# A change to a kernel

A Trainium2 kernel in Tile. Each change is traced through the code before it is run; then its result is given, and at the end why.

## The inputs

From the reference program:

~~~python
D_MODEL = 1024
BATCH = 1
SEQ = 256
DEPTH = 2
RW_HEADS = 8
RW_HEAD_DIM = 64
RW_WIDTH = RW_HEADS * RW_HEAD_DIM
RW_DECAY_LORA = 64
RW_AAA_LORA = 64
RW_VRES_LORA = 32
RW_GATE_LORA = 160
RW_SPLITS = (RW_WIDTH, RW_WIDTH, RW_WIDTH, RW_DECAY_LORA, RW_AAA_LORA, RW_GATE_LORA)
RW_COLS = 3 * RW_WIDTH + RW_DECAY_LORA + RW_AAA_LORA + RW_GATE_LORA
GN_EPS = 64e-5
SSD_HEADS = 16
SSD_HEAD_DIM = 64
SSD_WIDTH = SSD_HEADS * SSD_HEAD_DIM
SSD_GROUPS = 4
SSD_STATE = 128
SSD_CONV = 4
SSD_CHUNK = 128
SSD_XBC = SSD_WIDTH + 2 * SSD_GROUPS * SSD_STATE
SSD_SPLITS = (SSD_WIDTH, SSD_XBC, SSD_HEADS)
SSD_COLS = SSD_WIDTH + SSD_XBC + SSD_HEADS
FOX_HEADS = 8
FOX_HEAD_DIM = 64
FOX_WIDTH = FOX_HEADS * FOX_HEAD_DIM
FOX_BLOCK = 128
FOX_SPLITS = (FOX_WIDTH, FOX_WIDTH, FOX_WIDTH, FOX_HEADS)
FOX_COLS = 3 * FOX_WIDTH + FOX_HEADS
N_BRANCH = 3
GATE_COLS = N_BRANCH * D_MODEL
IN_SPLITS = (RW_COLS, SSD_COLS, FOX_COLS, GATE_COLS)
FFN_DENSE = 2816
N_EXPERTS = 8
TOP_K = 2
~~~

The reference program's inputs, by name, type and shape:

~~~text
x: float32 [1, 256, 1024]
c: float32 [1, 1024]
ada_w: float32 [2, 1024, 6144]
ada_b: float32 [2, 6144]
norm_mix: float32 [2, 1024]
norm_ffn: float32 [2, 1024]
w_in: float32 [2, 1024, 9528]
rw_mu: float32 [2, 1824]
rw_w0: float32 [2, 512]
rw_w_up: float32 [2, 64, 512]
rw_a0: float32 [2, 512]
rw_a_up: float32 [2, 64, 512]
rw_g_up: float32 [2, 160, 512]
rw_k_k: float32 [2, 512]
rw_k_a: float32 [2, 512]
rw_r_k: float32 [2, 8, 64]
rw_lnx_w: float32 [2, 512]
rw_lnx_b: float32 [2, 512]
rw_v0: float32 [1, 512]
rw_v_down: float32 [1, 1024, 32]
rw_v_up: float32 [1, 32, 512]
ssd_conv_w: float32 [2, 4, 2048]
ssd_conv_b: float32 [2, 2048]
ssd_dt_bias: float32 [2, 16]
ssd_a_log: float32 [2, 16]
ssd_d: float32 [2, 16]
ssd_norm: float32 [2, 1024]
fox_f_bias: float32 [2, 8]
fox_q_gain: float32 [2, 64]
fox_k_gain: float32 [2, 64]
gate_b: float32 [2, 3072]
proj_rw: float32 [2, 512, 1024]
proj_ssd: float32 [2, 1024, 1024]
proj_fox: float32 [2, 512, 1024]
w_out: float32 [2, 1024, 1024]
ffn_w_gu: float32 [1, 1024, 5632]
ffn_w_down: float32 [1, 2816, 1024]
moe_router: float32 [1, 1024, 8]
moe_w_gu: float32 [1, 8, 1024, 7168]
moe_w_down: float32 [1, 8, 3584, 1024]
~~~

## The kernel

This version passes the check below. Parts that the changes do not touch are left out, as marked.

~~~python
import math
from contextlib import ExitStack
import concourse.bass as bass
import concourse.tile as tile
from concourse import mybir
from concourse._compat import with_exitstack
F32 = mybir.dt.float32
F32R = mybir.dt.float32r
BF16 = mybir.dt.bfloat16
I32 = mybir.dt.int32
U8 = mybir.dt.uint8
AF = mybir.ActivationFunctionType
ALU = mybir.AluOpType
AX = mybir.AxisListType.X
PSUM = bass.MemoryType.PSUM
P = 128
T = 256
D = 1024
KD = D // P
EPS = 1e-6
GN_EPS = 64e-5
KAPPA = 0.5 * math.exp(-0.5)
RW = 512
SSD_OFF = 1824
XBC_OFF = SSD_OFF + 1024
FOX_OFF = XBC_OFF + 2048
FOX_W = 1560
GATE_OFF = FOX_OFF + FOX_W
FFN = 2816
EXPERTS = 8
FFE = 3584
ATANH_TERMS = 8
NSPLIT = 4
NUNIT = 16
NSSD = 7
@with_exitstack
def trunk(
    ctx: ExitStack, tc: tile.TileContext,
    x, c, ada_w, ada_b, norm_mix, norm_ffn, w_in, rw_mu, rw_w0, rw_w_up, rw_a0, rw_a_up,
    rw_g_up, rw_k_k, rw_k_a, rw_r_k, rw_lnx_w, rw_lnx_b, rw_v0, rw_v_down, rw_v_up,
    ssd_conv_w, ssd_conv_b, ssd_dt_bias, ssd_a_log, ssd_d, ssd_norm,
    fox_f_bias, fox_q_gain, fox_k_gain, gate_b, proj_rw, proj_ssd, proj_fox, w_out,
    ffn_w_gu, ffn_w_down, moe_router, moe_w_gu, moe_w_down, out, dbg=None, stop=None,
):
    nc = tc.nc
    pe, act, dve, pool = nc.tensor, nc.scalar, nc.vector, nc.gpsimd
    cst = ctx.enter_context(tc.tile_pool(name="cst", bufs=1))
    per = ctx.enter_context(tc.tile_pool(name="per", bufs=1))
    psum = ctx.enter_context(tc.tile_pool(name="psum", bufs=1, space=PSUM))
    serial = [0]
    def nm(s):
        serial[0] += 1
        return f"{s}_{serial[0]}"
    def dump(name, ap):
        if dbg and name in dbg:
            nc.sync.dma_start(dbg[name], ap if ap.dtype == F32 else ap.bitcast(F32))
    def const(name, shape, dtype=F32):
        return cst.tile(shape, dtype, name=name, tag=name)
    def keep(tag, shape, dtype=F32, bufs=1):
        return per.tile(shape, dtype, name=nm(tag), tag=tag, bufs=bufs)
    def small(cols, key="", bufs=4):
        return per.tile([P, cols], F32, name=nm("sm"), tag=f"sm{key}{cols}", bufs=bufs)
    def dbank():
        return psum.tile([P, 512], F32, name=nm("pd"), tag="pd", bufs=2)
    def mbank():
        return psum.tile([P, 512], F32, name=nm("pm"), tag="pm", bufs=4)
    def sbank():
        return psum.tile([P, 512], F32, name=nm("ps"), tag="ps", bufs=2)
    ident = const("ident", [P, P])
    pool.memset(ident, 0.0)
    pool.affine_select(out=ident, in_=ident, compare_op=ALU.not_equal, fill=1.0, base=0,
                       pattern=[[-1, P]], channel_multiplier=1)
    ones = const("ones", [P, P])
    pool.memset(ones, 1.0)
    mhalf = const("mhalf", [P, 64])
    pool.memset(mhalf, -0.5)
    wstack = ctx.enter_context(ExitStack())
    stage = [wstack.enter_context(tc.tile_pool(name="wts", bufs=1)), 3, NSPLIT, 512]
    def mm(o, lhsT, rhs, start=True, stop=True):
        pe.matmul(o, lhsT, rhs, start=start, stop=stop)
    def mm3(o, a, b, start, stop):
        mm(o, a[0], b[0], start, False)
        mm(o, a[0], b[1], False, False)
        mm(o, a[1], b[0], False, stop)
    def transpose(o, i, n=P):
        pe.transpose(o, i, ident[:n, :n])
    def rsq(dst, src):
        pool.tensor_tensor(dst, src, mhalf[:src.shape[0], :src.shape[1]], op=ALU.pow)
    def raw_piece(k, w):
        raw = stage[0].tile([P, 2048], F32, name=nm("raw"), tag="raw", bufs=stage[1])
        return raw[:, :k * w].rearrange("p (k w) -> p k w", k=k)
    def load_raw(src, k, w):
        v = raw_piece(k, w)
        nc.sync.dma_start(v, src)
        return v
    def split_part(raw):
        k, w = raw.shape[1:]
        hi, lo = [stage[0].tile([P, stage[3]], F32R, name=nm(n), tag=n, bufs=stage[2])[:, :k * w].rearrange("p (k w) -> p k w", k=k)
                  for n in ("hi", "lo")]
        act.activation(hi, raw, AF.Copy)
        dve.tensor_sub(lo, raw, hi.bitcast(F32))
        return hi, lo
    def rows(src, r0, n, w0, w):
        return src[r0:r0 + n, w0:w0 + w].rearrange("(k p) w -> p k w", p=P)
    class Scope:
        def __init__(self, name, stack):
            self.pool = stack.enter_context(tc.tile_pool(name=name, bufs=1))
        def __call__(self, tag, shape, dtype=F32, bufs=1):
            return self.pool.tile(shape, dtype, name=nm(tag), tag=tag, bufs=bufs)
    def unit(mx, a, b, dtype=F32):
        return mx("u", [P, a, b], dtype, bufs=NUNIT)
    xr = keep("xr", [P, 2, D])
# ... lines 113 to 131 left out
    def mod_put(l, part, half, ps):
        o = part * 8 + half * 4
        return dve.tensor_tensor(mods[l][part][:, half * 4:half * 4 + 4], ps, adab[l][:, o:o + 4], op=ALU.add)
    mod_raw, mod_late = [], []
    def mod_load(sc, deep):
        l, part, half = mod_queue.pop(0)
        c0 = part * D + half * 512
        raws = []
        for k0 in range(0, KD, 1 if deep else 2):
            if deep:
                raw = sc("u", [P, 1, 512], bufs=NUNIT)
            else:
                raw = sc("araw", [P, 2, 512], bufs=2)
            nc.gpsimd.dma_start(raw, rows(ada_w[l], k0 * P, raw.shape[1] * P, c0, 512))
            raws += [raw[:, i, :] for i in range(raw.shape[1])]
        mod_raw.append((raws, (l, part, half)))
    def mod_add(sc, raws, key):
        for kt, raw in enumerate(raws):
            if kt == 0:
                acc = sc("u", [P, 512], bufs=NUNIT) if sc is mx else sc("macc", [P, 512], bufs=2)
                dve.tensor_scalar_mul(acc, raw, silc[:, kt:kt + 1])
            else:
                dve.scalar_tensor_tensor(acc, raw, silc[:, kt:kt + 1], acc, op0=ALU.mult, op1=ALU.add)
        mod_late.append((acc, *key))
    def mod_finish():
        if mod_late:
            acc, l, part, half = mod_late.pop(0)
            ps = dbank()
            for j in range(4):
                mm(ps[:, j:j + 1], acc[:, j * P:(j + 1) * P], ones[:, 0:1])
            mod_put(l, part, half, ps[:, 0:4])
    def mod_half_pe(mx, l, part, half):
        ps = mbank()
        for kg in range(2):
            raw = load_raw(rows(ada_w[l], kg * 512, 512, part * D + half * 512, 512), 4, 512)
            for q in range(4):
                mm(ps[32 * q:32 * q + 32, :], silc[:, 4 * kg + q:4 * kg + q + 1].broadcast_to([P, 32]), raw[:, q, :], kg == 0, kg == 1)
        acc = mx("u", [P, 512], bufs=NUNIT)
        act.activation(acc, ps, AF.Copy, scale=1.0 / 32)
        ps = dbank()
        for j in range(4):
            mm(ps[:, j:j + 1], acc[:, j * P:(j + 1) * P], ones[:, 0:1])
        return mod_put(l, part, half, ps[:, 0:4])
    stack = ExitStack()
    mx = Scope("mix0", stack)
# ... lines 177 to 181 left out
    NMIX, NFFN, SNORM, CONVB, GATEB, QG, KG = 47, 55, 63, 71, 87, 111, 112
    CONVW = 0
    def load_params(l):
        queues = [nc.scalar, nc.gpsimd] if l == 0 else [nc.gpsimd]
        def dm(o, i):
            queues.append(queues.pop(0))
            queues[-1].dma_start(o, i)
        pr = keep("h32", [P, P], bufs=2)
        pool.memset(pr, 0.0)
        def put(at, vec, n):
            dm(pr[at:at + n, :], vec.rearrange("(r f) -> r f", f=P))
# ... lines 193 to 198 left out
        dm(pr[RK:RK + 4, :], rw_r_k[l].rearrange("(j h) f -> j (h f)", h=2))
        put(LNW, rw_lnx_w[l], 4)
        put(LNB, rw_lnx_b[l], 4)
        if l > 0:
            put(V0, rw_v0[l - 1], 4)
        put(NMIX, norm_mix[l], 8)
        put(NFFN, norm_ffn[l], 8)
        put(SNORM, ssd_norm[l], 8)
        put(CONVB, ssd_conv_b[l], 16)
        put(GATEB, gate_b[l], 24)
        for h in range(2):
            dm(pr[QG:QG + 1, h * 64:h * 64 + 64], fox_q_gain[l:l + 1, :])
            dm(pr[KG:KG + 1, h * 64:h * 64 + 64], fox_k_gain[l:l + 1, :])
        pb = keep("h32", [P, P], bufs=2)
        pool.memset(pb, 0.0)
        dm(pb[CONVW:CONVW + 64, :], ssd_conv_w[l].rearrange("k (r f) -> (k r) f", f=P))
        pp = keep("pp", [P, P])
        pph = keep("pph", [P, P])
        pq = keep("pq", [P, P])
        pqh = keep("pqh", [P, P])
        ps = mbank()
        transpose(ps[:, 0:P], pr)
        transpose(ps[:, P:2 * P], pb)
        act.activation(pp, ps[:, 0:P], AF.Copy)
        act.activation(pq, ps[:, P:2 * P], AF.Copy)
        dve.tensor_scalar_mul(pph, pp, 0.5)
        dve.tensor_scalar_mul(pqh, pq, 0.5)
        omu = keep("omu", [P, 15])
        dve.tensor_scalar(omu, pp[:, MU:MU + 15], -1.0, 1.0, op0=ALU.mult, op1=ALU.add)
        c2 = keep("c2", [P, 4])
        dve.tensor_scalar(c2, pph[:, KA:KA + 4], -1.0, 1.0, op0=ALU.mult, op1=ALU.add)
        hrow = keep("hrow", [P, 56])
        dm(hrow[:, 0:16], ssd_dt_bias[l].partition_broadcast(P))
        dm(hrow[:, 16:24], fox_f_bias[l].partition_broadcast(P))
        dm(hrow[:, 24:40], ssd_a_log[l].partition_broadcast(P))
        dm(hrow[:, 40:56], ssd_d[l].partition_broadcast(P))
        aneg = keep("aneg", [P, 16])
        act.activation(aneg, hrow[:, 24:40], AF.Exp)
        dve.tensor_scalar_mul(aneg, aneg, -1.0)
        dcol = keep("dcol", [P, 8])
        dv = hrow[:, 40:56].rearrange("p (j h) -> p j h", h=2)
        for h in range(2):
            dve.tensor_copy(dcol[h * 64:h * 64 + 64, :], dv[h * 64:h * 64 + 64, :, h])
        qg = keep("qg", [P, 2])
        pool.memset(qg, 1.0)
        dve.tensor_scalar(qg[0:64, 0:1], pp[0:64, QG:QG + 1], 0.125, None, op0=ALU.mult)
        dve.tensor_copy(qg[0:64, 1:2], pp[0:64, KG:KG + 1])
        return dict(pp=pp, pph=pph, pq=pq, pqh=pqh, omu=omu, c2=c2, hrow=hrow, aneg=aneg, dcol=dcol, qg=qg)
    def load_lora(l):
        wau = keep("wau", [P, RW])
        nc.gpsimd.dma_start(wau[0:64, :], rw_w_up[l])
        nc.gpsimd.dma_start(wau[64:128, :], rw_a_up[l])
        gu0 = keep("gu0", [P, RW])
        nc.gpsimd.dma_start(gu0, rw_g_up[l, 0:128, :])
        gu1 = keep("gu1", [32, RW])
        nc.gpsimd.dma_start(gu1, rw_g_up[l, 128:160, :])
        return wau, gu0, gu1
    mod_queue = [(l, p, h) for l, parts in ((0, (2, 4, 3, 5)), (1, (1, 0, 2, 4, 3, 5))) for p in parts for h in range(2)]
    def mod_next(sc, deep=False):
        mod_finish()
        if deep and mod_raw:
            mod_add(sc, *mod_raw.pop(0))
        if mod_queue:
            mod_load(sc, deep)
        if not deep and mod_raw:
            mod_add(sc, *mod_raw.pop(0))
    def mod_flush(sc):
        while mod_raw:
            mod_add(sc, *mod_raw.pop(0))
        while mod_late:
            mod_finish()
    def mod_row(dgs, l, part, scale, row):
        for half in range(2):
            dg = dgs()
            m = mods[l][part][:, half * 4:half * 4 + 4]
            dve.tensor_tensor(dg, ident.unsqueeze(1).broadcast_to([P, 4, P]), m.unsqueeze(2).broadcast_to([P, 4, P]), op=ALU.mult)
            ps = dbank()
            mm(ps, ones, dg.rearrange("p a b -> p (a b)"))
            act.activation(row[half], ps, AF.Copy, scale=scale)
    def mod_affine(l, p_scale, p_shift, gain):
        a = keep(f"ma{p_scale}", [P, KD])
        dve.scalar_tensor_tensor(a, mods[l][p_scale], 1.0, gain, op0=ALU.add, op1=ALU.mult)
        return a, mods[l][p_shift]
    def xnorm(xn):
        ss = small(2)
        for t in range(2):
            act.activation(xn[:, t, :], xr[:, t, :], AF.Square, accum_out=ss[:, t:t + 1])
        dve.tensor_scalar(ss, ss, 1.0 / D, EPS, op0=ALU.mult, op1=ALU.add)
        rs = small(2)
        rsq(rs, ss)
        for t in range(2):
            dve.tensor_scalar_mul(xn[:, t, :], xr[:, t, :], rs[:, t:t + 1])
        return xn
    def affine_split(ps, a, b, hi, lo):
        w = ps.shape[-1]
        h32 = keep("h32", [P, T], bufs=2)[:, :w]
        dve.tensor_scalar(h32, ps, a, b, op0=ALU.mult, op1=ALU.add)
        act.activation(hi, h32, AF.Copy)
        dve.tensor_sub(lo, h32, hi.bitcast(F32))
    def norm_cols(aff, xn):
        xnorm(xn)
        for k2 in range(KD // 2):
            ps = mbank()
            for k in range(2):
                for t in range(2):
                    transpose(ps[:, k * T + t * P:k * T + (t + 1) * P], xn[:, t, (2 * k2 + k) * P:(2 * k2 + k + 1) * P])
            for k in range(2):
                kt = 2 * k2 + k
                affine_split(ps[:, k * T:(k + 1) * T], aff[0][:, kt:kt + 1], aff[1][:, kt:kt + 1], hh[:, kt, :], hl[:, kt, :])
    def accumulate(o, raw, y):
        kin, w = raw.shape[1:]
        step = min(kin, stage[3] // w)
        for k0 in range(0, kin, step):
            hi, lo = split_part(raw[:, k0:k0 + step, :])
            for k in range(step):
                kt = k0 + k
                mm3(o, (hi[:, k, :], lo[:, k, :]), (y[0][:, kt, :], y[1][:, kt, :]), kt == 0, kt == kin - 1)
    def stationary(raw, n, evac):
        ps = dbank()
        for q in range(0, n, P):
            m = min(P, n - q)
            o = ps[:m, q * 2:q * 2 + T]
            accumulate(o, raw[:, :, q:q + m], (hh, hl))
            evac(q // P, o)
    def project_cols(wsrc, c0, n, evac):
        for p0 in range(0, n, 256):
            w = min(256, n - p0)
            stationary(load_raw(rows(wsrc, 0, D, c0 + p0, w), KD, w), w, lambda i, ps: evac(p0 // P + i, ps))
    def project_rows(wsrc, c0, y):
        raw = load_raw(rows(wsrc, 0, D, c0, 256), KD, 256)
        ps = [dbank()[:, :256], sbank()[:, :256]]
        for kg in range(4):
            hi, lo = split_part(raw[:, 2 * kg:2 * kg + 2, :])
            for t in range(2):
                tb = slice(t * P, (t + 1) * P)
                for k in range(2):
                    kt = 2 * kg + k
                    mm3(ps[t], (y[0][:, kt, tb], y[1][:, kt, tb]), (hi[:, k, :], lo[:, k, :]), kt == 0, kt == KD - 1)
        return ps
    def split(src, hi, lo):
        act.activation(hi, src, AF.Copy)
        dve.tensor_sub(lo, src, hi.bitcast(F32))
# ... lines 341 to 363 left out
    def pair(a, b):
        return keep(a, [P, KD, T], F32R), keep(b, [P, KD, T], F32R)
    def hblock(hb):
        return slice(hb * 64, hb * 64 + 64)
# ... lines 368 to 385 left out
        def shift(dst, ps, i):
            m = ps.shape[0]
            act.activation(dst, ps, AF.Copy, scale=omu[:m, i:i + 1])
            dve.scalar_tensor_tensor(dst[:, 1:T], ps[:, 0:T - 1], pp[:m, MU + i:MU + i + 1], dst[:, 1:T], op0=ALU.mult, op1=ALU.add)
# ... lines 390 to 404 left out
    def rwkv_half(mx, l, prm, lora, jp, shift, wa, gl, vd, vup, y):
        pp, pph, c2 = prm["pp"], prm["pph"], prm["c2"]
        wau, gu0, gu1 = lora
        J = range(2)
        u = lambda: unit(mx, 2, T)
        col = lambda a, base, jj: a[:, base + 2 * jp + jj:base + 2 * jp + jj + 1]
        k, r = u(), u()
# ... lines 412 to 432 left out
        L = u()
# ... lines 434 to 459 left out
        rsq(rs, ss)
        rx = unit(mx, 2, 256)
        dve.tensor_copy(rx.rearrange("p t (h f) -> p (t h) f", f=64), rs.unsqueeze(2).broadcast_to([P, 8, 64]))
        ps = mbank().rearrange("p (j t) -> p j t", j=2)
# ... lines 464 to 482 left out
        for jj in J:
            dve.scalar_tensor_tensor(rk[:, jj, :], r[:, jj, :], col(pp, RK, jj), kn[:, jj, :], op0=ALU.mult, op1=ALU.mult)
        vrow, brow = unit(mx, 2, 256), unit(mx, 2, 256)
        ps = mbank().rearrange("p (c f) -> p c f", c=2)
        for ch in range(2):
# ... lines 488 to 495 left out
        s0 = mx("s0", [P, 2, 64])
        yrow = unit(mx, 2, 256)
        bc4 = lambda a: a.unsqueeze(1).broadcast_to([P, 4, P])
        heads = [(q // 2, hblock(q % 2), slice(q * 64, q * 64 + 64)) for q in range(4)]
# ... lines 500 to 507 left out
                    ps = mbank()
                    hp = hblock(hb)
                    for jj in J:
                        mm(ps[:, jj * 256:jj * 256 + 256], src[hp, jj, cs], ar[jj][hp, ch, :, :])
                    dve.copy_predicated(dst.rearrange("p (j b) m t -> p j b (m t)", b=2)[:, :, hb],
                                        mmask.rearrange("p m t -> p (m t)").unsqueeze(1).broadcast_to([P, 2, 2 * P]),
                                        ps.rearrange("p (q m) -> p q m", q=2))
            mbs.append(mats[:, 0])
            mks.append(mats[:, 1])
        for ch in range(2):
            tm, um = unit(mx, 4, P), unit(mx, 4, P)
            tms.append(tm)
            ums.append(um)
            pool.tensor_copy(tm, bc4(ident))
            pool.tensor_copy(um, bc4(ident))
            dve.copy_predicated(um, bc4(ztmask[0]), mbs[ch][:, :, 0, :])
            py = four()
            for q in range(4):
                transpose(py[:, q, :], mbs[ch][:, q, 0, :])
            dve.copy_predicated(tm, bc4(zmask[0]), py)
        for lv in range(1, 6):
            yas = []
            for ch in range(2):
                py = four()
                for q in range(4):
                    mm(py[:, q, :], mbs[ch][:, q, 0, :], tms[ch][:, q, :])
                yas.append(unit(mx, 4, P))
                act.activation(yas[ch], py, AF.Copy)
            for ch in range(2):
                pz = four()
                for q in range(4):
                    mm(pz[:, q, :], ums[ch][:, q, :], yas[ch][:, q, :])
                dve.copy_predicated(tms[ch], bc4(zmask[lv]), pz)
            for ch in range(2):
                pz = four()
                for q in range(4):
                    transpose(pz[:, q, :], tms[ch][:, q, :])
                act.activation(ums[ch], pz, AF.Copy)
        h0, h1 = slice(0, 64), slice(64, 128)
        for ch in range(2):
            py = mbank()[:, :256].rearrange("p (q t) -> p q t", q=4)
            for q in range(4):
                mm(py[h1, q, :], mbs[ch][:, q, 0, h1], tms[ch][:, q, h0])
            ya = unit(mx, 4, 64)
            act.activation(ya[h1], py[h1], AF.Copy)
            pz = mbank()[:, :256].rearrange("p (q t) -> p q t", q=4)
            for q in range(4):
                mm(pz[h0, q, :], ya[h1, q, :], ums[ch][h1, q, h1])
            act.activation(ums[ch][h0, :, h1], pz[h0], AF.Copy)
        for ch in range(2):
            mb, mk, um = mbs[ch], mks[ch], ums[ch]
            pb = [mbank().rearrange("p (q f) -> p q f", f=64) for _ in range(2)]
            halves = lambda a, i: a.rearrange("p (j b) f -> p j b f", b=2)[:, :, i]
            for q, (jj, hp, f) in enumerate(heads):
                o = pb[q % 2][:, jj, :]
                mm(o, mk[:, q, 0, :], vrow[:, ch, f], True, ch == 0)
                if ch == 1:
                    mm(o, ar[jj][hp, 1, 0, :], s0[hp, jj, :], False, True)
            rr = mx("rr", [P, 4, 64])
            for hb in range(2):
                act.activation(halves(rr, hb), pb[hb][:, 0:2, :], AF.Copy)
            psa = mbank().rearrange("p (q f) -> p q f", f=64)
            for q in range(4):
                mm(psa[:, q, :], um[:, q, :], rr[:, q, :])
            sa = mx("sa", [P, 4, 64])
            act.activation(sa, psa[:, 0:4, :], AF.Copy)
            for q, (jj, hp, f) in enumerate(heads):
                o = pb[q % 2][:, 2 + jj, :]
                mm(o, mb[:, q, 1, :], sa[:, q, :], True, False)
                mm(o, mk[:, q, 1, :], vrow[:, ch, f], False, ch == 0)
                if ch == 1:
                    mm(o, ar[jj][hp, 1, 1, :], s0[hp, jj, :], False, True)
            for hb in range(2):
                act.activation(halves(yrow[:, ch, :].rearrange("p (q f) -> p q f", f=64), hb), pb[hb][:, 2:4, :], AF.Copy)
            if ch == 0:
                pst = mbank().rearrange("p (q f) -> p q f", f=64)
                for q, (jj, hp, f) in enumerate(heads):
                    mm(pst[hp, jj, :], brow[:, 0, f], sa[:, q, :], True, False)
                    mm(pst[hp, jj, :], brow[:, 1, f], vrow[:, 0, f], False, True)
                dve.tensor_tensor(s0, pst[:, 0:2, :], dec0.unsqueeze(2).broadcast_to([P, 2, 64]), op=ALU.mult)
        yg = yrow.rearrange("p c (h f) -> p (c h) f", f=64)
        mean, var, rs = small(8, "r"), small(8, "r"), small(8, "r")
        dve.tensor_reduce(mean, yg, AX, ALU.add)
        dve.tensor_scalar_mul(mean, mean, 1.0 / 64)
        bc8 = lambda a: a.unsqueeze(2).broadcast_to([P, 8, 64])
        dve.tensor_tensor(yg, yg, bc8(mean), op=ALU.subtract)
        sq = unit(mx, 8, 64)
        act.activation(sq, yg, AF.Square)
        dve.tensor_reduce(var, sq, AX, ALU.add)
        dve.tensor_scalar(var, var, 1.0 / 64, GN_EPS, op0=ALU.mult, op1=ALU.add)
        rsq(rs, var)
        dve.tensor_tensor(yg, yg, bc8(rs), op=ALU.mult)
        yt = u()
        for jj in J:
            j = 2 * jp + jj
            js = slice(j * P, (j + 1) * P)
            ps = mbank()
            for ch in range(2):
                transpose(ps[:, ch * P:(ch + 1) * P], yrow[:, ch, jj * P:(jj + 1) * P])
            act.activation(yt[:, jj, :], ps[:, :T], AF.Identity, scale=col(pp, LNW, jj), bias=col(pp, LNB, jj))
            mm(ps[:, T:], bones, rk[:, jj, :])
            bo = mx("t1", [P, T], bufs=2)
            dve.tensor_mul(bo, ps[:, T:], v[:, jj, :])
            dve.tensor_add(yt[:, jj, :], yt[:, jj, :], bo)
            pg = mbank()[:, :T]
            mm(pg, gu0[:, js], gl[:, 0, :], True, False)
            mm(pg, gu1[:, js], gl[0:32, 1, :], False, True)
            dve.tensor_mul(yt[:, jj, :], yt[:, jj, :], pg)
        jh = slice(2 * jp, 2 * jp + 2)
        split(yt, y[:, 0, jh, :], y[:, 1, jh, :])
        dump(f"yrw{l}{jp}", yt)
    def ssd(mx, l, prm, dtr):
        hrow, aneg = prm["hrow"], prm["aneg"]
        dtx, dta, nac = small(32, "s", 10), small(32, "s", 10), small(32, "s", 10)
        c2h = "p (c h) -> p c h"
        dve.tensor_tensor(dtx.rearrange(c2h, c=2), dtr[:, :, 0:16], hrow[:, 0:16].unsqueeze(1).broadcast_to([P, 2, 16]), op=ALU.add)
        dt = softplus(dtx, 32, "s")
        dve.tensor_tensor(dta.rearrange(c2h, c=2), dt.rearrange(c2h, c=2), aneg.unsqueeze(1).broadcast_to([P, 2, 16]), op=ALU.mult)
        ps = sbank()
        mm(ps[:, 0:32], uincl, dta)
        mm(ps[:, 32:48], ones, dta[:, 0:16])
        dve.tensor_scalar_mul(nac, ps[:, 0:32], -1.0)
        dte = small(16, "s")
        dve.tensor_tensor(dte, ps[:, 32:48], nac[:, 0:16], op=ALU.add)
        act.activation(dte, dte, AF.Exp)
        yh = mx("ysh", [P, KD, T], F32R)
        yl = mx("ysl", [P, KD, T], F32R)
        return [yh, yl], lambda g: ssd_group(mx, l, prm, g, dt, dta, nac, dte, yh, yl)
    def ssd_group(mx, l, prm, g, dt, dta, nac, dte, yh, yl):
# ... lines 637 to 640 left out
        def conv(q, ps):
            i = tiles[q]
            cu = mx("cu", [P, T], bufs=2)
            act.activation(cu, ps, AF.Identity, scale=pqh[:, CONVW + 48 + i:CONVW + 49 + i], bias=pph[:, CONVB + i:CONVB + i + 1])
            for s in range(1, 4):
                w = CONVW + 16 * (3 - s) + i
                dve.scalar_tensor_tensor(cu[:, s:T], ps[:, 0:T - s], pqh[:, w:w + 1], cu[:, s:T], op0=ALU.mult, op1=ALU.add)
            th = mx("zt", [P, T], bufs=2)
            act.activation(th, cu, AF.Tanh)
            dve.scalar_tensor_tensor(xb[:, q, :], th, 1.0, cu, op0=ALU.add, op1=ALU.mult)
# ... lines 651 to 666 left out
        brow, prev = sb[:, 0, :], sb[:, 1:3, :].rearrange("p a b -> p (a b)")
        sc = sv(4, P)
        cb, xe = sc[:, 0:2, :], sc[:, 2:4, :].rearrange("p a b -> p (a b)")
        ps = sbank().rearrange("p (a b) -> p a b", a=4)
        for ch in range(2):
# ... lines 672 to 682 left out
        for ch in range(2):
# ... lines 684 to 693 left out
            psd = seg()
            mm(psd.rearrange("p e t -> p (e t)"), identb, nmt.rearrange("p e t -> p (e t)"), True, False)
            for e in range(4):
                mm(psd[:, e, :], hc(dta, ch)[:, e:e + 1].broadcast_to([P, P]), uincl, False, e == 3)
            wm = sv(4, P)
            for e in range(4):
# ... lines 700 to 702 left out
            for e in range(4):
                o = py[hblock(e % 2), (e // 2) * P:(e // 2) * P + P]
                f = slice(e * 64, e * 64 + 64)
                mm(o, xdt[:, ch, f], wm[:, e, :], True, ch == 0)
                if ch == 1:
                    mm(o, prev[:, f], ce[:, e, :], False, True)
            for q in range(2):
                dve.scalar_tensor_tensor(y1[:, q, cs], xb[:, q, cs], dcol[:, 2 * g + q:2 * g + q + 1], py[:, q * P:(q + 1) * P], op0=ALU.mult, op1=ALU.add)
        def gate(i, ps):
            zt = mx("zt", [P, T], bufs=2)
            act.activation(zt, ps, AF.Tanh, scale=0.5)
            dve.scalar_tensor_tensor(zt, zt, 1.0, ps, op0=ALU.add, op1=ALU.mult)
            dve.scalar_tensor_tensor(y1[:, i, :], y1[:, i, :], 0.5, zt, op0=ALU.mult, op1=ALU.mult)
# ... lines 716 to 733 left out
    def fox(mx, l, prm, dtr):
        hrow, qg = prm["hrow"], prm["qg"]
        fx = small(16, "f", 10)
        dve.tensor_tensor(fx.rearrange("p (c h) -> p c h", c=2), dtr[:, :, 16:24], hrow[:, 16:24].unsqueeze(1).broadcast_to([P, 2, 8]), op=ALU.add)
        dve.tensor_scalar_mul(fx, fx, -1.0)
        nlf = softplus(fx, 16, "f")
        y = mx("b8", [P, 2, 4, T], F32R, bufs=3)
        return [y[:, 0], y[:, 1]], lambda hf: fox_half(mx, l, qg, nlf, hf, y)
    def fox_half(mx, l, qg, nlf, hf, y):
        qkv = []
        ss, rs = small(16, "f", 10), small(16, "f", 10)
        for g in range(3):
            ps = project_rows(w_in[l], FOX_OFF + 16 + g * 512 + hf * 256, (hh, hl))
            o = unit(mx, 2, 256)
            for t in range(2):
                act.activation(o[:, t, :], ps[t], AF.Copy)
            if g < 2:
                sq = unit(mx, 2, 256)
                act.activation(sq, o, AF.Square)
                dve.tensor_reduce(ss[:, g * 8:g * 8 + 8], sq.rearrange("p t (h f) -> p (t h) f", f=64), AX, ALU.add)
# ... lines 754 to 759 left out
        for jj in range(2):
            j = 2 * hf + jj
            ka, qa = unit(mx, 2, T), unit(mx, 2, T)
            pool.memset(qa[64:65], 1.0)
            for e in range(2):
                h = 2 * j + e
                f = slice((2 * jj + e) * 64, (2 * jj + e) * 64 + 64)
                ps = mbank()
                for t in range(2):
                    transpose(ps[0:64, t * P:(t + 1) * P], qkv[1][:, t, f])
                    transpose(ps[0:64, T + t * P:T + (t + 1) * P], qkv[0][:, t, f])
                mm(ps[64:65, 0:P], nlf[:, h:h + 1], uincl)
                mm(ps[64:65, P:2 * P], nlf[:, 8 + h:9 + h], uincl, True, False)
                mm(ps[64:65, P:2 * P], nlf[:, h:h + 1], ones, False, True)
                act.activation(ka[0:65, e, :], ps[0:65, 0:T], AF.Copy, scale=qg[0:65, 1:2])
                act.activation(qa[0:64, e, :], ps[0:64, T:], AF.Copy, scale=qg[0:64, 0:1])
            po = mbank()[:, :T]
            for t in range(2):
                n = P * (t + 1)
                psc = mbank().rearrange("p (e k) -> p e k", e=2)
                for e in range(2):
                    mm(psc[:, e, :n], qa[0:65, e, t * P:(t + 1) * P], ka[0:65, e, :n], True, False)
                    mm(psc[:, e, t * P:n], identb, nmq, False, True)
                nmx, sm, rc = small(2, "f", 9), small(2, "f", 9), small(2, "f", 9)
                dve.tensor_reduce(nmx, psc[:, :, :n], AX, ALU.max, negate=True)
                pr = unit(mx, 2, T)
                for e in range(2):
                    act.activation(pr[:, e, :n], psc[:, e, :n], AF.Exp, bias=nmx[:, e:e + 1], accum_out=sm[:, e:e + 1])
                dve.reciprocal(rc, sm)
                dve.tensor_tensor(pr[:, :, :n], pr[:, :, :n], rc.unsqueeze(2).broadcast_to([P, 2, n]), op=ALU.mult)
                pt = mbank().rearrange("p (e s q) -> p e s q", e=2, s=2)
                for e in range(2):
                    for s in range(t + 1):
                        transpose(pt[:, e, s, :], pr[:, e, s * P:(s + 1) * P])
                pts = mx("u", [P, 2, 2, P], bufs=NUNIT)
                act.activation(pts[:, :, :t + 1, :], pt[:, :, :t + 1, :], AF.Copy)
                for e in range(2):
                    f = slice((2 * jj + e) * 64, (2 * jj + e) * 64 + 64)
                    for s in range(t + 1):
                        mm(po[hblock(e), t * P:(t + 1) * P], qkv[2][:, s, f], pts[:, e, s, :], s == 0, s == t)
            act.activation(y[:, 0, j, :], po, AF.Copy)
            dve.tensor_sub(y[:, 1, j, :], po, y[:, 0, j, :].bitcast(F32))
    def merge(mx, l, prm, b, merged, y, wp, kin):
        for q in range(4):
            graw = load_raw(rows(w_in[l], 0, D, GATE_OFF + b * D + q * 256, 256), KD, 256)
            praw = load_raw(rows(wp, 0, kin * P, q * 256, 256), kin, 256)
            for o in range(2):
                jo = 2 * q + o
                oc = slice(o * P, (o + 1) * P)
                ps = dbank()
                accumulate(ps[:, :T], graw[:, :, oc], (hh, hl))
                gt = mx("gt", [P, T], bufs=2)
                act.activation(gt, ps[:, :T], AF.Tanh, scale=0.5, bias=prm["pph"][:, GATEB + b * 8 + jo:GATEB + b * 8 + jo + 1])
                accumulate(ps[:, T:], praw[:, :, oc], y)
                if b == 0:
                    dve.scalar_tensor_tensor(merged[:, jo, :], gt, 1.0, ps[:, T:], op0=ALU.add, op1=ALU.mult)
                else:
                    dve.scalar_tensor_tensor(gt, gt, 1.0, ps[:, T:], op0=ALU.add, op1=ALU.mult)
                    dve.tensor_add(merged[:, jo, :], merged[:, jo, :], gt)
            if l == 0 and b > 0:
                mod_next(mx, True)
    def project_out(mx, l, merged, gm, mh, ml):
        for j in range(0, KD, 2):
            split(merged[:, j:j + 2, :], mh[:, j:j + 2, :], ml[:, j:j + 2, :])
        for q in range(4):
            qs = slice((q % 2) * 256, (q % 2) * 256 + 256)
            ps = project_rows(w_out[l], q * 256, (mh, ml))
            tmp = unit(mx, 2, 256)
            for t in range(2):
                dve.tensor_tensor(tmp[:, t, :], ps[t], gm[q // 2][:, qs], op=ALU.mult)
            xq = xr[:, :, q * 256:(q + 1) * 256]
            dve.tensor_add(xq, xq, tmp)
    def ffn(ff, w_gu, w_down, gf):
        acc = [mbank() for _ in range(4)]
        steps = FFN // 256
        def up(s):
            ps = []
            for side in range(2):
                raw = load_raw(rows(w_gu, 0, D, side * FFN + s * 256, 256), KD, 256)
                b = (dbank, sbank)[side]()
                for o in range(2):
                    accumulate(b[:, o * T:(o + 1) * T], raw[:, :, o * P:(o + 1) * P], (hh, hl))
                ps.append(b)
            a = ff("fa", [P, 512], bufs=2)
            act.activation(a, ps[0], AF.Silu)
            dve.tensor_mul(a, a, ps[1])
            ah = ff("fah", [P, 2, T], F32R, bufs=2)
            al = ff("fal", [P, 2, T], F32R, bufs=2)
            split(a, ah.rearrange("p k t -> p (k t)"), al.rearrange("p k t -> p (k t)"))
            return ah, al
        def down(s, ah, al):
            raw = load_raw(rows(w_down, s * 256, 256, 0, D), 2, D)
            for k in range(2):
                for hf in range(2):
                    hi, lo = split_part(raw[:, k:k + 1, hf * 512:hf * 512 + 512])
                    for t in range(2):
                        tb = slice(t * P, (t + 1) * P)
                        mm3(acc[2 * t + hf], (ah[:, k, tb], al[:, k, tb]), (hi[:, 0, :], lo[:, 0, :]),
                            s == 0 and k == 0, s == steps - 1 and k == 1)
        a = up(0)
        for s in range(steps):
            nxt = up(s + 1) if s + 1 < steps else None
            down(s, *a)
            a = nxt
            mod_next(ff)
            if s == 0:
                mod_row(lambda: ff("dg", [P, 4, P]), 0, 5, 1.0, [gf[:, 0:512], gf[:, 512:D]])
        for t in range(2):
            for hf in range(2):
                hs = slice(hf * 512, hf * 512 + 512)
                tmp = ff("otmp", [P, 512], bufs=2)
                dve.tensor_mul(tmp, acc[2 * t + hf], gf[:, hs])
                dve.tensor_add(xr[:, t, hs], xr[:, t, hs], tmp)
    def moe(ff, xn, aff, router, w_gu, w_down, gf):
        rt = ff("rt", [P, KD, EXPERTS])
        nc.gpsimd.dma_start(rt, router.rearrange("(k p) e -> p k e", p=P))
        ps = mbank()
        for t in range(2):
            tb = slice(t * P, (t + 1) * P)
            o = ps[:, t * 8:t * 8 + 8]
            for kt in range(KD):
                mm(o, hh[:, kt, tb].bitcast(F32), rt[:, kt, :], kt == 0, False)
                mm(o, hl[:, kt, tb].bitcast(F32), rt[:, kt, :], False, kt == KD - 1)
        lg = ff("lg", [P, 2, 8])
        act.activation(lg.rearrange("p t e -> p (t e)"), ps[:, :16], AF.Copy)
        tri = ff("tri", [P, 8, 8])
        pool.affine_select(out=tri, in_=ones[:, 0:64].rearrange("p (a b) -> p a b", a=8), compare_op=ALU.is_gt, fill=0.0, base=0,
                           pattern=[[1, 8], [-1, 8]], channel_multiplier=0)
        iota = ff("iota", [P, P])
        iotai = ff("iotai", [P, P], I32)
        pool.iota(iotai, pattern=[[1, P]], base=0, channel_multiplier=0)
        dve.tensor_copy(iota, iotai)
        lge = lg.rearrange("p t e -> p (t e)").unsqueeze(2).broadcast_to([P, 16, 8])
        gt = ff("gtc", [P, 2, 8, 8])
        ge = ff("gec", [P, 2, 8, 8])
        for t in range(2):
            other = lg[:, t, :].unsqueeze(1).broadcast_to([P, 8, 8])
            mine = lg[:, t, :].unsqueeze(2).broadcast_to([P, 8, 8])
            dve.tensor_tensor(gt[:, t], other, mine, op=ALU.is_gt)
            dve.tensor_tensor(ge[:, t], other, mine, op=ALU.is_equal)
            dve.tensor_tensor(ge[:, t], ge[:, t], tri, op=ALU.mult)
        fl = "p t a b -> p (t a) b"
        dve.tensor_add(gt.rearrange(fl), gt.rearrange(fl), ge.rearrange(fl))
        sel = ff("sel", [P, 2, 8])
        self_ = sel.rearrange("p t e -> p (t e)")
        dve.tensor_reduce(self_, gt.rearrange(fl), AX, ALU.add)
        dve.tensor_scalar(self_, self_, 2.0, None, op0=ALU.is_lt)
        nmx, sm = small(2), small(2)
        dve.tensor_reduce(nmx, lg, AX, ALU.max, negate=True)
        comb = ff("comb", [P, 2, 8])
        for t in range(2):
            act.activation(comb[:, t, :], lg[:, t, :], AF.Exp, bias=nmx[:, t:t + 1])
        dve.tensor_mul(comb, comb, sel)
        dve.tensor_reduce(sm, comb, AX, ALU.add)
        dve.reciprocal(sm, sm)
        dve.tensor_tensor(comb, comb, sm.unsqueeze(2).broadcast_to([P, 2, 8]), op=ALU.mult)
        dump("comb", comb)
        ps = mbank()
        mm(ps[:, 0:8], ustr, sel[:, 0, :])
        mm(ps[:, 8:16], ustr, sel[:, 1, :], True, False)
        mm(ps[:, 8:16], ones, sel[:, 0, :], False, True)
        mm(ps[:, 16:24], ones, sel[:, 0, :], True, False)
        mm(ps[:, 16:24], ones, sel[:, 1, :], False, True)
        pos = ff("pos", [P, 2, 8])
        dve.tensor_copy(pos.rearrange("p t e -> p (t e)"), ps[:, 0:16])
# ... lines 925 to 969 left out
        def down(e, s, a, py):
            pt = sbank()
            for k in range(4):
                transpose(pt[:, k * P:(k + 1) * P], a[:, k * P:(k + 1) * P])
            ah = ff("fah", [P, 4, P], F32R, bufs=2)
            al = ff("fal", [P, 4, P], F32R, bufs=2)
            act.activation(ah.rearrange("p k t -> p (k t)"), pt, AF.Copy)
            dve.tensor_sub(al.rearrange("p k t -> p (k t)"), pt, ah.rearrange("p k t -> p (k t)").bitcast(F32))
            for k2 in range(2):
                hi, lo = split_part(load_raw(rows(w_down[e], s * 512 + k2 * 256, 256, 0, D), 2, D))
                for k in range(2):
                    kt = 2 * k2 + k
                    for hf in range(2):
                        hs = slice(hf * 512, hf * 512 + 512)
                        mm3(py[hf], (ah[:, kt, :], al[:, kt, :]), (hi[:, k, hs], lo[:, k, hs]), s == 0 and kt == 0, s == steps - 1 and kt == 3)
        def scatter(py, slt, sw):
            for hf in range(2):
                hs = slice(hf * 512, hf * 512 + 512)
                yw = ff("yw", [P, 512], bufs=2)
                act.activation(yw, py[hf], AF.Copy, scale=sw)
                for t in range(2):
                    po = sbank()
                    mm(po, slt[:, t, :], yw)
                    dve.tensor_add(facc[:, t, hs], facc[:, t, hs], po)
        steps = FFE // 512
        def experts(again=False):
            got = {0: gather(0)}
            pend = None
            for e in range(EXPERTS):
                for s in range(steps):
# ... lines 1000 to 1002 left out
                    if s == 0:
                        py = [dbank() for _ in range(2)]
                    if s == 2 and e == 0 and not again:
                        mod_row(lambda: ff("dg", [P, 4, P]), 1, 5, 1.0, [gf[:, 0:512], gf[:, 512:D]])
                    if s == 3 and e + 1 < EXPERTS:
                        got[e + 1] = gather(e + 1)
                    pend = (e, s, a, py, got[e])
            finish(*pend)
        def finish(e, s, a, py, g):
            down(e, s, a, py)
            if s == steps - 1:
                scatter(py, *g[2:])
        experts()
        if stop != "noover":
            over = nc.values_load(mosti[0:1, 0:1], min_val=0, max_val=T)
            with tc.If(over > P):
                dve.tensor_scalar_add(pos, pos, -float(P))
                experts(True)
        for t in range(2):
            dve.tensor_mul(facc[:, t, :], facc[:, t, :], gf)
# ... lines 1023 to 1026 left out
    for l in range(2):
# ... lines 1028 to 1033 left out
        with stack:
            norm_cols(mod_affine(l, 1, 0, prm["pp"][:, NMIX:NMIX + 8]), mx("b8", [P, 2, D], bufs=3))
            dump(f"hh{l}", hh)
            if l == 0:
                with tc.issue_after(first_dve.ins):
# ... lines 1039 to 1042 left out
                                       pattern=[[1, P]], channel_multiplier=-1)
                    ustr = const("ustr", [P, P])
                    pool.affine_select(out=ustr, in_=ones, compare_op=ALU.is_gt, fill=0.0, base=0,
                                       pattern=[[1, P]], channel_multiplier=-1)
                    lstr = const("lstr", [P, P])
                    pool.affine_select(out=lstr, in_=ones, compare_op=ALU.is_gt, fill=0.0, base=0,
                                       pattern=[[-1, P]], channel_multiplier=1)
                    mmask = const("mmask", [P, 2, P], U8)
                    dve.tensor_copy(mmask[:, 0, :], ustr)
                    dve.tensor_copy(mmask[:, 1, :], uincl)
                    nmt = const("nmt", [P, 4, P], BF16)
                    nmq = const("nmq", [P, P], BF16)
                    for i in range(4):
                        dve.tensor_scalar(nmt[:, i, :], lstr, -1e30, None, op0=ALU.mult)
                    dve.tensor_scalar(nmq, ustr, -1e30, None, op0=ALU.mult)
                    headsel = const("headsel", [P, 2])
                    pool.memset(headsel, 0.0)
                    pool.memset(headsel[0:64, 0:1], 1.0)
                    pool.memset(headsel[64:128, 1:2], 1.0)
                    bones = const("bones", [P, P])
                    pool.memset(bones, 0.0)
                    pool.memset(bones[0:64, 0:64], 1.0)
                    pool.memset(bones[64:128, 64:128], 1.0)
                    rmask = const("rmask", [P, 4, P], BF16)
                    pool.memset(rmask, 1.0)
                    pool.memset(rmask[:, :, 0:1], 0.0)
                    zmask, ztmask = [], []
                    prev = ident
                    for lv in range(7):
                        m2 = 2 << lv
                        nb = P // m2
                        same = unit(mx, 1, P)[:, 0, :]
                        if nb > 1:
                            ind = unit(mx, 1, P)[:, 0, :]
                            pool.affine_select(out=ind[:nb], in_=ones[:nb], compare_op=ALU.is_ge, fill=0.0, base=0,
                                               pattern=[[1, P]], channel_multiplier=-m2)
                            pool.affine_select(out=ind[:nb], in_=ind[:nb], compare_op=ALU.is_ge, fill=0.0, base=m2 - 1,
                                               pattern=[[-1, P]], channel_multiplier=m2)
                            ps = mbank()
                            pe.matmul(ps[:, :P], ind[:nb], ind[:nb], start=True, stop=True)
                            dve.tensor_copy(same, ps[:, :P])
                        else:
                            dve.tensor_copy(same, ones)
                        diff = unit(mx, 1, P)[:, 0, :]
                        dve.tensor_sub(diff, same, prev)
                        zm = const(f"zm{lv}", [P, P], U8)
                        ztm = const(f"ztm{lv}", [P, P], U8)
                        dve.tensor_mul(zm, diff, lstr)
                        dve.tensor_mul(ztm, diff, ustr)
                        zmask.append(zm)
                        ztmask.append(ztm)
                        prev = same
            dtr = small_cols(l, mx)
            y_rw, rw = rwkv(mx, l, prm, lora)
            rw(0)
            y_ssd, sd = ssd(mx, l, prm, dtr)
            for g in range(2):
                sd(g)
                mod_next(mx)
            rw(1)
            for g in range(2, 4):
                sd(g)
                mod_next(mx)
            merged = mx("b8", [P, KD, T], bufs=3)
            y_fox, fx = fox(mx, l, prm, dtr)
            fx(0)
            merge(mx, l, prm, 0, merged, y_rw, proj_rw[l], 4)
            fx(1)
            merge(mx, l, prm, 1, merged, y_ssd, proj_ssd[l], 8)
            mod_finish()
            gm = [mx("u", [P, 512], bufs=NUNIT) for _ in range(2)]
            mod_row(lambda: unit(mx, 4, P), l, 2, 0.5, gm)
            merge(mx, l, prm, 2, merged, y_fox, proj_fox[l], 4)
            dump(f"merged{l}", merged)
            hh, hl = pair("hh", "hl")
            mod_flush(mx)
            project_out(mx, l, merged, gm, hh, hl)
        dump(f"xm{l}", xr)
        with ExitStack() as stack:
            if l == 1:
                wstack.close()
            ff = Scope(f"ff{l}", stack)
            if l == 1:
                stage = [ff.pool, 6, 3, 2048]
            aff = mod_affine(l, 4, 3, prm["pp"][:, NFFN:NFFN + 8])
            hh, hl = pair("hh", "hl")
            gf = ff("gf", [P, D])
            xn = ff("xn", [P, 2, D])
            norm_cols(aff, xn)
            if l == 0:
                ffn(ff, ffn_w_gu[0], ffn_w_down[0], gf)
                dump("x1", xr)
                hh, hl = pair("hh", "hl")
            else:
                moe(ff, xn, aff, moe_router[0], moe_w_gu[0], moe_w_down[0], gf)
_INS = ['x', 'c', 'ada_w', 'ada_b', 'norm_mix', 'norm_ffn', 'w_in', 'rw_mu', 'rw_w0', 'rw_w_up', 'rw_a0', 'rw_a_up',
        'rw_g_up', 'rw_k_k', 'rw_k_a', 'rw_r_k', 'rw_lnx_w', 'rw_lnx_b', 'rw_v0', 'rw_v_down', 'rw_v_up',
        'ssd_conv_w', 'ssd_conv_b', 'ssd_dt_bias', 'ssd_a_log', 'ssd_d', 'ssd_norm',
        'fox_f_bias', 'fox_q_gain', 'fox_k_gain', 'gate_b', 'proj_rw', 'proj_ssd', 'proj_fox', 'w_out',
        'ffn_w_gu', 'ffn_w_down', 'moe_router', 'moe_w_gu', 'moe_w_down']
_OUTS = [((1, T, D), 'float32')]
def kernel(**inputs):
    import numpy as _np
    import concourse.bacc as _bacc
    import concourse.tile as _tile
    from concourse import mybir as _mybir
    from concourse.bass_utils import run_bass_kernel_spmd as _run
    nc = _bacc.Bacc("TRN2", target_bir_lowering=False, num_devices=1)
    arrays, args = {}, []
    for name in _INS:
        a = _np.ascontiguousarray(inputs[name])
        arrays[f"in_{name}_dram"] = a
        args.append(nc.dram_tensor(f"in_{name}_dram", a.shape, _mybir.dt.from_np(a.dtype), kind="ExternalInput").ap())
    for i, (shape, dtype) in enumerate(_OUTS):
        dt = _mybir.dt.from_np(_np.dtype(dtype))
        args.append(nc.dram_tensor(f"out_{i}_dram", shape, dt, kind="ExternalOutput").ap())
    with _tile.TileContext(nc) as tc:
        trunk(tc, *args)
    r = _run(nc, [arrays], core_ids=[0])
    got = tuple(r.results[0][f"out_{i}_dram"] for i in range(len(_OUTS)))
    return got[0]
~~~

## The check

Each version is built for the chip and then run in the instruction-level simulator with its race detector on. The run must end, and the outputs must be finite and agree with the reference within bounds. A version can fail by a data race, a semaphore race, a deadlock, NaN or inf, wrong values, a read of memory that it has not written, or a refusal by the build. The simulator fills memory that was never written with NaN and refuses most reads of bytes that still belong to an earlier tile. Tile gives a tile its slot at its first write; tiles of one tag take their slots in the order in which the code first writes them, while other ready work may be reordered; a deadlock over slots is found when the kernel is built.

## Change 1, to the kernel above

~~~diff
--- before.py
+++ after.py
@@ -33,6 +33,7 @@
 NSPLIT = 4
 NUNIT = 16
 NSSD = 7
+MOD_LEFT = (14, 0)
 @with_exitstack
 def trunk(
     ctx: ExitStack, tc: tile.TileContext,
@@ -254,11 +255,11 @@
         nc.gpsimd.dma_start(gu1, rw_g_up[l, 128:160, :])
         return wau, gu0, gu1
     mod_queue = [(l, p, h) for l, parts in ((0, (2, 4, 3, 5)), (1, (1, 0, 2, 4, 3, 5))) for p in parts for h in range(2)]
-    def mod_next(sc, deep=False):
+    def mod_next(sc, left, deep=False):
         mod_finish()
         if deep and mod_raw:
             mod_add(sc, *mod_raw.pop(0))
-        if mod_queue:
+        if len(mod_queue) > left:
             mod_load(sc, deep)
         if not deep and mod_raw:
             mod_add(sc, *mod_raw.pop(0))
@@ -563,13 +564,13 @@
                 mm(o, mk[:, q, 0, :], vrow[:, ch, f], True, ch == 0)
                 if ch == 1:
                     mm(o, ar[jj][hp, 1, 0, :], s0[hp, jj, :], False, True)
-            rr = mx("rr", [P, 4, 64])
+            rr = unit(mx, 4, 64)
             for hb in range(2):
                 act.activation(halves(rr, hb), pb[hb][:, 0:2, :], AF.Copy)
             psa = mbank().rearrange("p (q f) -> p q f", f=64)
             for q in range(4):
                 mm(psa[:, q, :], um[:, q, :], rr[:, q, :])
-            sa = mx("sa", [P, 4, 64])
+            sa = unit(mx, 4, 64)
             act.activation(sa, psa[:, 0:4, :], AF.Copy)
             for q, (jj, hp, f) in enumerate(heads):
                 o = pb[q % 2][:, 2 + jj, :]
@@ -816,8 +817,8 @@
                 else:
                     dve.scalar_tensor_tensor(gt, gt, 1.0, ps[:, T:], op0=ALU.add, op1=ALU.mult)
                     dve.tensor_add(merged[:, jo, :], merged[:, jo, :], gt)
-            if l == 0 and b > 0:
-                mod_next(mx, True)
+            if b > 0:
+                mod_next(mx, MOD_LEFT[l], True)
     def project_out(mx, l, merged, gm, mh, ml):
         for j in range(0, KD, 2):
             split(merged[:, j:j + 2, :], mh[:, j:j + 2, :], ml[:, j:j + 2, :])
@@ -861,7 +862,7 @@
             nxt = up(s + 1) if s + 1 < steps else None
             down(s, *a)
             a = nxt
-            mod_next(ff)
+            mod_next(ff, 8)
             if s == 0:
                 mod_row(lambda: ff("dg", [P, 4, P]), 0, 5, 1.0, [gf[:, 0:512], gf[:, 512:D]])
         for t in range(2):
@@ -1098,11 +1099,11 @@
             y_ssd, sd = ssd(mx, l, prm, dtr)
             for g in range(2):
                 sd(g)
-                mod_next(mx)
+                mod_next(mx, 0)
             rw(1)
             for g in range(2, 4):
                 sd(g)
-                mod_next(mx)
+                mod_next(mx, 0)
             merged = mx("b8", [P, KD, T], bufs=3)
             y_fox, fx = fox(mx, l, prm, dtr)
             fx(0)
~~~

### Trace

1. Hunks in diff order.
 - `MOD_LEFT = (14, 0)`: a Python constant.
 - `mod_next(sc, left, deep=False)`: loads only while `len(mod_queue) > left`. Touches tags `araw`, `macc`, `u`, and the order in which `mods[l][part]` is filled.
 - `rr`, `sa`: from own tags in `mx` to tag `u` (16 slots), shape [P,4,64].
 - `merge`: the call becomes `mod_next(mx, MOD_LEFT[l], True)` for both layers when `b > 0`.
 - `ffn`: `mod_next(ff, 8)`.
 - Layer loop: two `mod_next(mx, 0)` sites, each reached twice.

2. The queue by hand. `mod_queue` has parts (2, 4, 3, 5) for layer 0 and (1, 0, 2, 4, 3, 5) for layer 1, two halves each: 8 + 12 = 20 entries. The first eight, in order, are (0,2,0), (0,2,1), (0,4,0), (0,4,1), (0,3,0), (0,3,1), (0,5,0), (0,5,1).

3. Signature. `left` is positional and required. All printed calls pass it: `mod_next(mx, 0)`, `mod_next(mx, MOD_LEFT[l], True)`, `mod_next(ff, 8)`. In `merge`, `l` is a parameter. No printed call is left with the old form.

4. Layer 0 mixer, the four `mod_next(mx, 0)` calls. Each has 20, 19, 18, 17 > 0, so four loads: both halves of part 2 and of part 4. With `deep` false the add follows the load in the same call, and the finish of that half comes at the next call. After the fourth call 16 entries remain and `mod_late` holds (0,4,1).

5. Layer 0 `merge`. The call stands inside `for q in range(4)`, so b = 1 makes four calls.
 - q=0: `mod_finish` completes (0,4,1); 16 > 14, load (0,3,0).
 - q=1: add (0,3,0); 15 > 14, load (0,3,1).
 - q=2: finish (0,3,0), add (0,3,1); 14 > 14 is false.
 - q=3: finish (0,3,1); no load.
 
 For b = 2 all four calls do nothing. Before the change, eight loads happened here, which took (0,5,0), (0,5,1) and four layer-1 halves as well. Now 14 entries remain, headed by (0,5,0) and (0,5,1).

6. Does part 2 reach its reader? `mod_row(lambda: unit(mx, 4, P), l, 2, 0.5, gm)` comes after `merge` b = 1; (0,2,*) were finished by the third `mod_next(mx, 0)` call. Closed. Parts 4 and 3 feed `mod_affine(l, 4, 3, ...)` before `ffn`; steps 4 and 5 complete all four halves. Closed.

7. Who writes part 5 of layer 0, and when? `mod_flush(mx)` drains only `mod_raw` and `mod_late`, both empty by then; it does not touch `mod_queue`. So `ffn` is entered with no write of `mods[0][5]` traced by the printed code. First trip of the loop, s = 0:
 - `up(0)`, `up(1)`, `down(0, ...)`.
 - `mod_next(ff, 8)`: `mod_finish()` finds `mod_late` empty; 14 > 8, so `mod_load` pops (0,5,0) and loads it; `mod_add` accumulates it and appends it to `mod_late`. No `mod_put` is issued.
 - `if s == 0: mod_row(..., 0, 5, 1.0, ...)`: for half 0 it takes `m = mods[l][part][:, 0:4]` and runs `dve.tensor_tensor(dg, ident..., m..., op=ALU.mult)`.

 The write of those four columns is `mod_put(0, 5, 0, ...)`, reached only through `mod_finish` at s = 1. Half 1 is loaded at s = 1 and put at s = 2. Both reads are traced before their writes.

8. Could some earlier write cover these bytes? The allocation of `mods` and the start of the modulation are in lines 113–131 and 177–181, which are left out. The queue lists no parts 0 and 1 of layer 0, so those two are presumably made there with `mod_half_pe`. Part 5 is listed in the queue, and the printed writer for queued halves is `mod_put`. On the printed lines nothing writes part 5 before s = 1. A hidden zero fill would turn this into a zero gate and wrong values, but the printed code gives no sign of one.

9. Could Tile put the read behind the later write? Dependences are tracked as the code is traced: a read traced before a write becomes a write-after-read, so the write waits for the read. Reordering of ready work cannot reverse that. The suspicion stands and holds on every schedule.

10. What follows from the read. The columns have no earlier writer. If `mods[0][5]` is a tile of its own, it has no slot when it is read, since a slot comes at first write. If it is a slice of a wider tile, its bytes are unwritten, hence NaN. Either way the first faulty event is the read itself.

11. `rr` and `sa` on `u`. In the tail of `rwkv_half` the printed live `u` tiles are `r`, `v`, `rk`, `vrow`, `brow`, `yrow`, two `ums`, and possibly operands made in left-out lines; `tms` are last read in the half-level loop. That loop held `tms`, `ums` and `ya` tiles at once, so the two additions replace released ones. `mx("u", ...)` through `unit` gives a 1 KiB tile in a 2 KiB slot, which fits. Writers and readers keep their views. The exact count cannot be formed because part of `rwkv` is left out; no fault is visible.

12. Rest of the queue. `ffn` with left 8 loads six: (0,5,0), (0,5,1), (1,1,0), (1,1,1), (1,0,0), (1,0,1) at s = 0 to 5, finishing by s = 6 of 11 steps, so layer 1's `mod_affine(l, 1, 0, ...)` is served. In layer 1, four `mod_next(mx, 0)` load (1,2,*) and (1,4,*), and `merge` b = 1 loads (1,3,*) and (1,5,*). The part 2 row comes later, and the bare `mod_finish()` plus the b = 2 calls finish the rest before `moe`. Count: 4 + 2 + 6 + 4 + 4 = 20. The layer-1 side closes.

13. Space in layer 1's mixer: `araw`'s 2 × 4 KiB are new there, with 2 KiB saved by `rr` and `sa`. Layer 0 uses the same tag; hidden layer-1 tags keep the total from being formed.

14. Weighing. The certain fault is `mod_row` for (0, 5) at s = 0, whose operand gets its first write only at s = 1 and s = 2. The forecast is a read of memory never written; wrong values would need a hidden fill.

Verdict before the run: it reads memory that it has not written, or goes out of bounds (chance of passing: 4 in 100).

### Result

The version read memory that it had not written, or went out of bounds.

~~~text
RuntimeError: Attempt to read data for sbuf tensor mod05_14_104 (id: 25) accessed memory that's uninitialized
~~~

## Trying a fix

Step 7 found this: the read of `mod05_14_104`, by its name likely `mods[0][5]`, is the `mod_row` at `s == 0`. That row must follow the finish of (0,5,1) at s = 2; moving it keeps the queue limits 14 and 8, and `gf` has no earlier reader.

~~~diff
--- before.py
+++ after.py
@@ -864,5 +864,5 @@
             a = nxt
             mod_next(ff, 8)
-            if s == 0:
+            if s == 2:
                 mod_row(lambda: ff("dg", [P, 4, P]), 0, 5, 1.0, [gf[:, 0:512], gf[:, 512:D]])
         for t in range(2):
~~~

At s = 2 `mod_finish` has put both halves of part 5 before `mod_row` reads them, and 11 steps leave `gf` ready for its use after the loop. The patch adds no tile. `mod_row` takes `pd` banks between complete groups, as before. The remaining risk is a fault that the first one hid in layer 1, where `araw` and the deep loads are new; the kernel was built with them, which makes a pass likely. Chance of passing: 87 in 100.

The patched version passed the check.

The run confirms the order of puts and row, and that the fault the forecast feared in layer 1 does not show; no chip ran the patched version. The patch cures the fault and keeps every part of change 1. It gives up only the early place of the row. The row could also stand behind the `for s in range(steps):` loop, before `gf` is read. That the name means `mods[0][5]` rests on left-out lines, as the try's "likely" says.

## Why change 1 failed

The rule that decides the case comes from the code and the message: a read traced before its only writer finds bytes that its tile has not written, here uninitialized ones. Before change 1, layer 0's `merge` loaded without a limit, so both halves were put before `ffn` began. On a chip (not run) the instruction order would be the same, so the gate would be built from stale bytes: real harm by the code, not only a checker's objection.

The trace in hindsight. Step 7 decided it. The queue counts in steps 2, 4, 5 and 12 hold on recount.

Step 13 is right that `araw`'s bytes "are new there" in layer 1's mixer: before the change, four loads in layer 0's mixer loop, eight in its `merge` and eight in `ffn` emptied the queue of 20, so layer 1's `mod_next(mx)` calls loaded nothing. Step 11 is wrong to list `r` as live in the tail of `rwkv_half`: no line printed there reads it, and its last printed read makes `rk`.

The message settles step 8's doubt about a hidden zero fill: unwritten bytes were read. It does not settle step 10's choice between a tile of its own and a slice of a wider one; the name suggests the former. The kernel was built and the read ran until the simulator refused it, so step 10's remark that such a tile would have no slot is not what the message reports. Steps 8, 11 and 13 rested partly on left-out lines; the pass of the patched version bears out that the tiles of steps 11 and 13 fit.

To carry over. When work on a queue is deferred to a later loop, count for each item the trip that performs its final write, not the trip that loads it, and compare that with the first reader's place in trace order.
